# A change to a kernel

A Trainium2 kernel in raw Bass. Each change is traced through the code before it is run; then its result is given, and at the end why.

## The inputs

From the reference program:

~~~python
D_MODEL = 2048
BATCH = 1
SEQ = 256
DEPTH = 1
GRID_W = 64
N_MIXERS = 3
NORM_EPS = 1e-6
NEG_INF = -1e30
DA_HEADS = 8
DA_HEAD_DIM = 128
DA_WIDTH = DA_HEADS * 2 * DA_HEAD_DIM
DA_Q_BLOCK = 128
GLA_HEADS = 4
GLA_KEY_DIM = D_MODEL // 2
GLA_VAL_DIM = D_MODEL
GLA_DK = GLA_KEY_DIM // GLA_HEADS
GLA_DV = GLA_VAL_DIM // GLA_HEADS
GLA_GATE_RANK = 16
GLA_TAU = 16.0
GLA_CHUNK = 64
NA_HEADS = 64
NA_HEAD_DIM = 32
NA_WIDTH = NA_HEADS * NA_HEAD_DIM
NA_ROWS = 8
NA_COLS = 16
MOE_GROUPS = 4
MOE_EXPERTS_PER_GROUP = 8
MOE_EXPERTS = MOE_GROUPS * MOE_EXPERTS_PER_GROUP
MOE_TOP_K = 2
MOE_D_FF = 512
MOE_BLOCK = 128
kernel_name = "hybrid_diffattn_gla_natten_hmoe_encoder"
~~~

The reference program's inputs, by name, type and shape:

~~~text
x: float32 [1, 256, 2048]
c: float32 [1, 2048]
ada_w: float32 [1, 2048, 12288]
ada_b: float32 [1, 12288]
norm1_g: float32 [1, 2048]
norm2_g: float32 [1, 2048]
router_g_w: float32 [1, 2048, 4]
router_g_b: float32 [1, 4]
router_e_w: float32 [1, 2048, 32]
router_e_b: float32 [1, 32]
moe_w_gu: float32 [1, 32, 2048, 1024]
moe_w_d: float32 [1, 32, 512, 2048]
da_w_in: float32 [1, 2048, 6144]
da_w_out: float32 [1, 2048, 2048]
da_lam_q1: float32 [1, 128]
da_lam_k1: float32 [1, 128]
da_lam_q2: float32 [1, 128]
da_lam_k2: float32 [1, 128]
da_subln_g: float32 [1, 256]
gla_w_in: float32 [0, 2048, 6176]
gla_gate_w2_f: float32 [0, 16, 1024]
gla_gate_b_f: float32 [0, 1024]
gla_gate_w2_b: float32 [0, 16, 1024]
gla_gate_b_b: float32 [0, 1024]
gla_norm_g: float32 [0, 512]
gla_w_out: float32 [0, 2048, 2048]
na_w_in: float32 [0, 2048, 6144]
na_rpb: float32 [0, 64, 15, 31]
na_w_out: float32 [0, 2048, 2048]
final_g: float32 [2048]
~~~

## The kernel

This version passes the check below. Parts that the changes do not touch are left out, as marked.

~~~python
import math
from contextlib import ExitStack
import concourse.bass as bass
from concourse import mybir
P = 128
T = 256
TT = T // P
D = 2048
KT = D // P
HEADS, HD = 8, 128
VD = 2 * HD
EXPERTS, GROUPS, PER_GROUP = 32, 4, 8
FF = 512
FT = FF // P
SLOTS = 32
QUAD = 4
MAIN = EXPERTS // QUAD
EXTRA = 16
ITEMS = EXPERTS + EXTRA
EPS = 1e-6
LAM_INIT = 0.8 - 0.6 * math.exp(-0.3 * 0)
RING = 6
CH = 4096
# ... lines 24 to 32 left out
        self.engine, self.sem, self.base, self.n = engine, sem, 0, 0
# ... lines 34 to 37 left out
    def start_loop(self, turn, per_turn):
        self.before, self.per_turn = self.base + self.n, per_turn
        self.base, self.n = turn * per_turn + self.before, 0
    def end_loop(self, turns):
        assert self.n == self.per_turn, (self.n, self.per_turn)
        self.base, self.n = self.before + turns * self.per_turn, 0
def encoder_layer(nc, x, c, ada_w, ada_b, norm1_g, norm2_g, router_g_w, router_g_b, router_e_w, router_e_b,
# ... lines 45 to 47 left out
    ALU, ACT, AX = mybir.AluOpType, mybir.ActivationFunctionType, mybir.AxisListType
    X = AX.X
    ctx = ExitStack()
    with ctx:
        def sb(name, shape, dt=f32):
            return ctx.enter_context(nc.sbuf_tensor(name, shape, dt))
        def sem(name):
            return ctx.enter_context(nc.semaphore(name))
        ring = sb("ring", [P, RING, CH])
# ... lines 57 to 60 left out
        held = sb("held", [P, CH])
        ident = sb("ident", [P, P])
        ones = sb("ones", [P, P])
        before = sb("before", [P, P])
# ... lines 65 to 74 left out
        stat = sb("stat", [P, 48])
        x_tok = region_a[:].rearrange("p (a d) -> p a d", a=TT)
        attn_t = region_a[:].rearrange("p (k t) -> p k t", k=KT)
        y_acc = x_tok
        h_t = region_b[:].rearrange("p (k t) -> p k t", k=KT)
        x_res = region_b[:].rearrange("p (a d) -> p a d", a=TT)
# ... lines 81 to 84 left out
        final_gain = ada_ring[:, 0, :]
# ... lines 86 to 106 left out
        o_items = carve(0, D)
        gate2 = carve(2048, D)
        sel = carve(4096, TT, QUAD, SLOTS)
        sel_w = carve(4352, TT, QUAD, SLOTS)
        sel_t = carve(4608, TT, P)
        hid_s = [carve(4864 + 128 * i, P) for i in range(4)]
        hid_t = carve(5376, FT, SLOTS)
        y_tmp = carve(5504, TT, T)
        rank1 = carve(6016, TT, ITEMS)
        weight = carve(6112, TT, ITEMS)
# ... lines 117 to 127 left out
        extra_i = sb("extra_i", [P, EXTRA + 1], i32)
        psum = ctx.enter_context(nc.psum_tensor("psum", [P, 8, 512], f32))
        B_Q, B_K, B_V, B_S, B_AT, B_O, B_MOD = 0, 1, 2, 3, 5, 6, 7
        EARLY = ((0, 0), (0, 1), (1, 2), (0, 2), (1, 0), (1, 1))
        EARLY_STEP = (0, 0, 1, 2, 3, 4)
        EARLY_BANK = (B_Q, B_K, B_S + 1, B_V, B_AT, B_O)
        B_LOGIT = 2
        OUT_BANK = (B_Q, B_K, B_AT, B_O, B_S, B_S + 1, B_AT, B_O)
        GATE1_BANK = (B_V, B_S, B_S + 1, B_MOD)
        B_G, B_GU, B_HT, B_D = 0, 4, 5, 6
# ... lines 138 to 140 left out
        ssq, rstd = stat[:, 0:2], stat[:, 2:4]
# ... lines 142 to 147 left out
        ssq8 = stat[:, 26:42].rearrange("p (a b) -> p a b", a=2)
        w_loaded = [sem(f"w_loaded{i}") for i in range(RING)]
        spare_loaded = [sem(f"spare_loaded{i}") for i in range(len(SPARE))]
        w_used = sem("w_used")
        ada_loaded = [sem(f"ada_loaded{i}") for i in range(ADA_CH)]
        ada_used = sem("ada_used")
        vecs_loaded, x_loaded, router_loaded, x_again = map(sem, ("vecs_loaded", "x_loaded", "router_loaded",
                                                                  "x_again"))
        consts_step, consts_ready = sem("consts_step"), sem("consts_ready")
        dist_ready, spare_ready = sem("dist_ready"), sem("spare_ready")
        dve_step, act_step = sem("dve_step"), sem("act_step")
        vecs_transposed, cols_ready = sem("vecs_transposed"), sem("cols_ready")
        silu_exp = sem("silu_exp")
        lam_prod, lam_summed, lam_exp = sem("lam_prod"), sem("lam_summed"), sem("lam_exp")
        x_squared, x_mean, x_root, x_scaled = map(sem, ("x_squared", "x_mean", "x_root", "x_scaled"))
        x_transposed, x_copied = sem("x_transposed"), sem("x_copied")
        mod_summed, mod_ready = sem("mod_summed"), sem("mod_ready")
        a1_ready, h_ready = sem("a1_ready"), sem("h_ready")
        qkv_ready = sem("qkv_ready")
        s_done, s_read, max_ready, e_done, a_ready = map(sem, ("s_done", "s_read", "max_ready", "e_done", "a_ready"))
# ... lines 168 to 173 stand in the diff
        x1_transposed, x1_copied, logits_added, router_scaled, bias_spread, y_started = map(
            sem, ("x1_transposed", "x1_copied", "logits_added", "router_scaled", "bias_spread", "y_started"))
        shifted, route_exp, assigned, ranked, tables_ready = map(
            sem, ("shifted", "route_exp", "assigned", "ranked", "tables_ready"))
        selw_ready, counted = sem("selw_ready"), sem("counted")
        sel_ready, selt_done, selt_copied, gathered, items_ready = map(
            sem, ("sel_ready", "selt_done", "selt_copied", "gathered", "items_ready"))
# ... lines 181 to 188 stand in the diff
        def w_gu(e):
            return moe_w_gu[0, bass.ds(e, 1), :, :].rearrange("e (c p kk) n -> p (e c) (kk n)", p=P, kk=2)
        def w_d(e):
            return moe_w_d[0, bass.ds(e, 1), :, :].rearrange("e (j p kk) n -> p (e j) (kk n)", p=P, kk=2)
        def hidden_tiles(rows):
            return rows.rearrange("p (two j q kk) -> p two j kk q", two=2, j=2, kk=2)
# ... lines 195 to 199 left out
        def moe_slot(m, j):
            return moe_at(m, j) % RING
        def moe_loads(m, j):
            return m + (moe_at(m, j) // RING + 1)
        def slot_free(m, j):
            if not isinstance(m, int):
                return m * RING + (MOE_CH0 + j - RING + 1)
            last = moe_at(m, j) + RING * (m - 1)
# ... lines 208 to 213 stand in the diff
            m, j = SPARE[i]
            for half, dst in enumerate(spare_halves[i]):
                at = 2 * j + half
                queue.dma_start(dst.rearrange("p (c x) -> p c x", c=1), w_gu(m)[:, at:at + 1, :])\
                    .then_inc(spare_loaded[i], 16)
        def spare_gu(i, k, n):
# ... lines 220 to 229 left out
        def _(sp):
# ... lines 231 to 234 left out
            sp.dma_start(raw_adab[0:32, :], ada_b[0, 0:2 * D].rearrange("(k p) -> k p", p=P)).then_inc(vecs_loaded, 16)
            sp.dma_start(raw_pairs[0:32, :], ada_b[0, 2 * D:].rearrange("(c q) -> c q", q=VD)).then_inc(vecs_loaded, 16)
            sp.dma_start(raw_pairs[32:40, :], norm2_g[0].rearrange("(c q) -> c q", q=VD)).then_inc(vecs_loaded, 16)
            sp.dma_start(x_tok, x[0].rearrange("(a p) d -> p a d", p=P)).then_inc(x_loaded, 16)
            def load_head(h, par):
                for j in range(3):
                    sp.wait_ge(w_used, h * 3 + (j - RING + 1))
                    sp.dma_start(slot16(3 * par + j), w_in[:, :, bass.ds(h * VD + D * j, VD)])\
                        .then_inc(w_loaded[3 * par + j], 16)
            for n, (h, j) in enumerate(EARLY):
                sp.wait_ge(ada_used, ADA_CH * EARLY_STEP[n] + 1)
                sp.dma_start(slot16(n), w_in[:, :, h * VD + D * j:(h + 1) * VD + D * j]).then_inc(w_loaded[n], 16)
# ... lines 247 to 257 left out
            sp.dma_start(router_b[:, 0:GROUPS], router_g_b[0:1, :].to_broadcast([P, GROUPS])).then_inc(router_loaded, 16)
            sp.dma_start(router_b[:, GROUPS:],
                         router_e_b[0:1, :].to_broadcast([P, EXPERTS])).then_inc(router_loaded, 16)
            for ch in range(OUT_CH):
                n = QKV_CH + ch
                sp.wait_ge(w_used, n - RING + 1)
                sp.dma_start(slot16(n % RING), w_out[:, :, VD * ch:VD * (ch + 1)]).then_inc(w_loaded[n % RING], 16)
                if ch == 5:
                    load_spare(sp, 3)
                    sp.wait_ge(o_done, HEADS)
                    sp.wait_ge(ada_used, 24 * ADA_CH)
# ... lines 269 to 277 stand in the diff
                    s = moe_slot(m, j)
                    if j < 4:
                        sp.dma_start(ring[:, s, :].rearrange("p (c x) -> p c x", c=2),
                                     gu[:, 2 * j:2 * j + 2, :]).then_inc(w_loaded[s], 16)
                    else:
                        sp.dma_start(ring[:, s, :].rearrange("p (j x) -> p j x", j=1),
                                     dn[:, j - 4:j - 3, :]).then_inc(w_loaded[s], 16)
            load_item(0, 0)
            sp.wait_ge(w_used, MOE_CH0)
# ... lines 287 to 294 stand in the diff
                with sp.Fori(0, EXTRA // QUAD) as g:
# ... lines 296 to 310 stand in the diff
            nc.gpsimd.memset(ones[:], 1.0).then_inc(consts_ready, 1)
            step.link(nc.gpsimd.memset(ident[:], 0.0))
            nc.gpsimd.affine_select(out=ident[:], in_=ident[:], compare_op=ALU.not_equal, fill=1.0, base=0,
                                    pattern=[[-1, P]], channel_multiplier=1).then_inc(consts_ready, 1)
            step.link(nc.gpsimd.memset(before[:], 0.0))
            nc.gpsimd.affine_select(out=before[:], in_=before[:], compare_op=ALU.is_ge, fill=1.0, base=0,
# ... lines 317 to 321 left out
            def load_ada(b, early=False):
                for j in range(ADA_CH):
                    if not (isinstance(b, int) and b == 0):
                        gp.wait_ge(ada_used, b * ADA_CH + (j - ADA_CH + 1))
                    n = ADA_BLK // 2 if early else ADA_BLK
                    dst = ada_ring[:, j, :].rearrange("p (k n) -> p k n", k=4)
                    for i in range(ADA_BLK // n):
                        gp.dma_start(dst[:, :, n * i:n * (i + 1)],
                                     w_ada[:, 4 * j:4 * j + 4, bass.ds(b * n + D * i, n)]).then_inc(ada_loaded[j], 16)
# ... lines 331 to 335 left out
            gp.wait_ge(ada_used, 24 * ADA_CH)
            gp.wait_ge(mod_ready, 12)
# ... lines 338 to 340 left out
            gp.wait_ge(w_used, QKV_CH)
            gp.dma_start(x_res, x[0].rearrange("(a p) d -> p a d", p=P)).then_inc(x_again, 16)
            gp.wait_ge(w_used, MOE_CH0 + RING + 1)
            gp.wait_ge(mod_ready, 24)
            nc.gpsimd.tensor_tensor(diag, ident[:].unsqueeze(1).to_broadcast([P, KT, P]),
                                    mod[:, G2:G2 + KT].unsqueeze(2).to_broadcast([P, KT, P]), ALU.mult)\
                .then_inc(diag_ready, 1)
            gp.wait_ge(gate_spread, 8)
# ... lines 349 to 354 stand in the diff
            pe.wait_ge(vecs_loaded, 176)
            pe.wait_ge(consts_ready, 4)
            nc.tensor.transpose(psum[:, B_MOD, 0:54], raw_vecs[0:54, :], ident[0:54, 0:54])\
                .then_inc(vecs_transposed, 1)
            nc.tensor.transpose(psum[:, B_MOD, 128:160], raw_adab[0:32, :], ident[0:32, 0:32])
            for kk in range(2):
                last = nc.tensor.transpose(psum[:, B_MOD, 256 + 128 * kk:296 + 128 * kk],
                                           raw_pairs[0:40, :].rearrange("p (q kk) -> p kk q", kk=2)[:, kk, :],
                                           ident[0:40, 0:40])
            last.then_inc(vecs_transposed, 1)
            pe.wait_ge(lam_prod, 1)
            mm(psum[:, B_O, 0:2], ones[:], lam_tmp[:, 0:2], start=True, stop=True).then_inc(lam_summed, 1)
            def sum_mod(b, par):
# ... lines 368 to 372 left out
                for j in range(4):
                    natural = isinstance(b, int) and b < 8
                    cols = acc[:, par, P * j:P * (j + 1)] if natural else feature_pair(acc[:, par, :], j)
                    last = mm(psum[:, B_MOD, 4 * par + j:4 * par + j + 1], cols, ones[:, 0:1], start=True, stop=True)
                last.then_inc(mod_summed, 1)
            sum_mod(0, 0)
            for r in range(8):
# ... lines 380 to 383 left out
                for k in (2 * r, 2 * r + 1):
                    for a in range(TT):
                        at = (k % 2) * T + a * P
                        last = nc.tensor.transpose(psum[:, r % 4, at:at + P], x_tok[:, a, P * k:P * (k + 1)], ident[:])
                last.then_inc(x_transposed, 1)
            def scores(h, par):
# ... lines 390 to 393 left out
                for a in range(TT):
                    if not (isinstance(h, int) and h == 0):
                        pe.wait_ge(s_read, h * 2 + (a - 1))
                    for i in range(2):
                        last = mm(psum[:, B_S + a, T * i:T * (i + 1)], q_t[:, par, i, P * a:P * (a + 1)],
                                  k_t[:, par, i, :], start=True, stop=True)
                    last.then_inc(s_done, 1)
            def transpose_probs(h):
# ... lines 402 to 405 left out
                for a in range(TT):
                    pe.wait_ge(a_ready, h * 2 + (a + 1))
                    for kk in range(TT):
                        at = (TT * a + kk) * P
                        last = nc.tensor.transpose(psum[:, B_AT, at:at + P], prob[:, a, 0, P * kk:P * (kk + 1)],
                                                   ident[:])
                last.then_inc(at_done, 1)
            def attend(h, par):
# ... lines 414 to 416 left out
                for a in range(TT):
                    for kk in range(TT):
                        last = mm(psum[:, B_O, VD * a:VD * (a + 1)], prob_t[:, a, kk, :], v_tok[:, par, kk, :],
# ... lines 420 to 529 left out
            def transpose_x1(ch):
# ... lines 531 to 533 left out
                for k in range(2):
                    for a in range(TT):
                        at = k * T + a * P
                        last = nc.tensor.transpose(psum[:, ch % 2, at:at + P], feature_pair(x_res[:, a, :], 2 * ch + k),
                                                   ident[:])
                last.then_inc(x1_transposed, 1)
            def add_logits(ch):
# ... lines 541 to 543 left out
                for a in range(TT):
                    for k in range(2):
                        last = mm(psum[:, B_LOGIT, 36 * a:36 * (a + 1)], x1_t[:, ch % 2, k, P * a:P * (a + 1)],
                                  router_wa[:, 2 * ch + k, :], start=ch == 0 and a == 0 and k == 0,
                                  stop=ch == OUT_CH - 1 and k == 1, skip_group_check=True)
                last.then_inc(logits_added, 1)
# ... lines 550 to 556 left out
            for ch in range(2, OUT_CH):
# ... lines 558 to 561 left out
                if ch == 2:
                    pe.wait_ge(gate_ready, 4)
                    pe.wait_ge(router_loaded, 96)
                    for k in range(KT):
                        last = mm(psum[:, B_MOD, 0:36], mod[:, SH2 + k:SH2 + k + 1].to_broadcast([P, P]),
                                  router_w[:, k, :], start=k == 0, stop=k == KT - 1)
                    last.then_inc(bias_spread, 1)
                    transpose_x1(0)
                transpose_x1(ch - 1)
                add_logits(ch - 2)
            add_logits(OUT_CH - 2)
            transpose_x1(OUT_CH - 1)
            add_logits(OUT_CH - 1)
            pe.wait_ge(assigned, 1)
            mm(psum[:, B_HT, 0:32], before[:], chosen[:, 0, :], start=True, stop=True)
            mm(psum[:, B_HT, 32:64], before[:], chosen[:, 1, :], start=True, stop=False)
# ... lines 578 to 584 stand in the diff
                def gather(q):
                    for kk in range(4):
                        for a in range(TT):
                            k = 4 * q + kk
# ... lines 589 to 594 stand in the diff
                    for j in range(4):
                        s = moe_slot(m, j)
                        spare = SPARE.index((i, j)) if first and (i, j) in SPARE else None
                        if i == 0 and j < 3:
                            gather(j + 1)
                        if spare is not None:
                            pe.wait_ge(spare_loaded[spare], 32)
# ... lines 602 to 607 left out
                        for kk in range(4):
                            k = 4 * j + kk
                            w = hidden_tiles(ring[:, s, 2 * FF * kk:2 * FF * (kk + 1)])
                            for n in range(4):
                                last = mm(psum[32 * n:32 * n + 32, B_GU, 0:256].rearrange("p (a b) -> p a b", a=2),
                                          x_items[:, k, SLOTS * i:SLOTS * (i + 1)],
                                          w[:, :, n // 2, n % 2, :] if spare is None else spare_gu(spare, kk, n),
# ... lines 615 to 621 stand in the diff
                            pe.wait_ge(ht_copied, g * QUAD)
                        for a in range(TT):
                            last = nc.tensor.transpose(psum[:, B_HT, P * a:P * (a + 1)],
                                                       sel_w[:, a, :, :].rearrange("p a b -> p (a b)"), ident[:])
                        last.then_inc(selt_done, 1)
                    pe.wait_ge(hid_ready, m + 1)
                    if i == 0:
# ... lines 629 to 634 stand in the diff
                        s = moe_slot(m, j)
                        w = ring[:, s, :].rearrange("p (k n f) -> p k n f", k=2, n=4)
                        pe.wait_ge(w_loaded[s], moe_loads(m, j) * 16)
                        for kk in range(2):
                            k = 2 * (j - 4) + kk
                            for n in range(4):
                                last = mm(psum[32 * n:32 * n + 32, B_D + i % 2, :], hid_t[:, k, :], w[:, kk, n, :],
                                          start=k == 0, stop=k == FT - 1)
                        last.then_inc(w_used, 1)
# ... lines 644 to 651 left out
                for a in range(TT):
                    for n in range(4):
                        if first:
                            pe.wait_ge(o_gated, n + 1)
                        else:
                            pe.wait_ge(o_ready, g * 4 * QUAD + (4 * QUAD - 3 + n))
                        if a:
                            pe.wait_ge(y_added, g * 8 + (n + 1))
                        mm(psum[:, B_G + n, :], sel_t[:, a, :], o_items[:, 512 * n:512 * (n + 1)],
                           start=True, stop=True).then_inc(y_done, 1)
# ... lines 662 to 675 stand in the diff
            act.wait_ge(cols_ready, 1)
            A(silu_c[:], vcols[:, C_G:C_G + KT], ACT.Exp, scale=-1.0).then_inc(silu_exp, 1)
            act.wait_ge(lam_summed, 1)
            A(lam_tmp[:, 2:4], psum[:, B_O, 0:2], ACT.Exp).then_inc(lam_exp, 1)
            act.wait_ge(x_loaded, 16)
            for a in range(TT):
                A(region_b[:, D * a:D * (a + 1)], x_tok[:, a, :], ACT.Square,
                  accum_out=ssq[:, a:a + 1]).then_inc(x_squared, 1)
            act.wait_ge(x_mean, 1)
            A(rstd, rstd, ACT.Sqrt).then_inc(x_root, 1)
            for r in range(8):
                act.wait_ge(x_transposed, r + 1)
                A(region_b[:, 512 * r:512 * (r + 1)], psum[:, r % 4, :], ACT.Copy).then_inc(x_copied, 1)
            def exps(h):
                for a in range(TT):
                    act.wait_ge(max_ready, h * 2 + (a + 1))
                    for i in range(2):
                        A(prob[:, a, i, :], prob[:, a, i, :], ACT.Exp, bias=neg_max[:, a, i:i + 1],
                          accum_out=den[:, a, i:i + 1]).then_inc(e_done, 1)
            def copy_qkv(h, par, j):
                dst = (q_t, k_t, v_tok)[j][:, par, :, :].rearrange("p a b -> p (a b)")
                n = EARLY.index((h, j)) if isinstance(h, int) and h < 2 else None
                act.wait_ge(w_used, h * 3 + (j + 1) if n is None else n + 1)
                A(dst, psum[:, B_Q + j if n is None else EARLY_BANK[n], :], ACT.Copy,
                  scale=HD ** -0.5 if j == 0 else 1.0).then_inc(qkv_ready, 1)
            def copy_probs(h):
                act.wait_ge(at_done, h + 1)
                A(prob_t.rearrange("p a b c -> p (a b c)"), psum[:, B_AT, :], ACT.Copy).then_inc(at_copied, 1)
            def norm_out(h):
                act.wait_ge(o_done, h + 1)
                for a in range(TT):
                    A(o_norm[:, a, :], psum[:, B_O, VD * a:VD * (a + 1)], ACT.Square,
                      accum_out=osq[:, a:a + 1]).then_inc(o_squared, 1)
                act.wait_ge(o_mean, h + 1)
                A(omid, omid, ACT.Sqrt).then_inc(o_root, 1)
                act.wait_ge(o_rstd, h + 1)
                for a in range(TT):
                    A(o_norm[:, a, :], psum[:, B_O, VD * a:VD * (a + 1)], ACT.Copy,
                      scale=omid[:, a:a + 1]).then_inc(o_normed, 1)
            def copy_out(h):
                act.wait_ge(ot_done, h + 1)
                for half in range(2):
                    A(attn_t[:, bass.ds(h * 2 + half, 1), :].rearrange("p a b -> p (a b)"),
                      psum[:, B_AT, T * half:T * (half + 1)], ACT.Copy,
                      scale=vcols[:, SUB_G + half:SUB_G + half + 1]).then_inc(ot_copied, 1)
# ... lines 721 to 745 left out
            def keep_gate1(n, b):
                act.wait_ge(gate_spread, n + 1)
                A(paired(gate1[:, 512 * n:512 * (n + 1)]), by_tile(psum[:, b, :]), ACT.Copy).then_inc(gate_ready, 1)
# ... lines 749 to 753 left out
            for ch in range(OUT_CH):
                act.wait_ge(x1_ready, ch + 1)
                for a in range(TT):
                    if ch + a:
                        act.wait_ge(x1_squared, TT * ch + a)
                    A(junk, x_res[:, a, VD * ch:VD * (ch + 1)], ACT.Square,
                      accum_out=ssq8[:, a, ch:ch + 1]).then_inc(x1_squared, 1)
# ... lines 761 to 766 left out
            A(rstd, rstd, ACT.Sqrt).then_inc(x1_root, 1)
            act.wait_ge(shifted, 1)
            A(rt_exp_in, rt_exp_in, ACT.Exp).then_inc(route_exp, 1)
            act.wait_ge(shifted, 2)
            A(rt_gap, rt_gap, ACT.Exp).then_inc(route_exp, 1)
            def keep_spread(vec, first_spread, as_pairs):
                for n in range(4):
                    act.wait_ge(gate_spread, first_spread + n)
                    dst, src = vec[:, 512 * n:512 * (n + 1)], psum[:, B_G + n, :]
# ... lines 776 to 782 stand in the diff
                    A(hid_s[0], psum[:, B_GU, 0:P], ACT.Exp, scale=-1.0).then_inc(gate_exp, 1)
# ... lines 784 to 789 stand in the diff
                        act.wait_ge(w_used, MOE_CH0 + RING + 2)
                        A(region_a[:], region_b[:], ACT.Copy).then_inc(y_started, 1)
                        keep_spread(gate2, 5, True)
                    if first and i == 2:
                        keep_spread(final_gain, 9, False)
# ... lines 795 to 818 stand in the diff
            v.memset(stat[:, 42:45], 1.0).then_inc(spare_ready, 1)
            step = Chain(dve, dve_step)
            dve.wait_ge(vecs_transposed, 2)
            v.tensor_copy(vcols[:], psum[:, B_MOD, 0:54]).then_inc(cols_ready, 1)
            step.link(v.tensor_copy(adab[:], psum[:, B_MOD, 128:160]))
            v.tensor_copy(pairs[:].rearrange("p (c kk) -> p kk c", kk=2),
                          psum[:, B_MOD, 256:512].rearrange("p (kk c) -> p kk c", kk=2)[:, :, 0:40]).then_inc(cols_ready, 1)
# ... lines 826 to 840 left out
            def ada_chunk(b, par, j):
# ... lines 842 to 844 left out
                for kk in range(4):
                    k = 4 * j + kk
                    w = ada_ring[:, j, ADA_BLK * kk:ADA_BLK * (kk + 1)]
                    if k == 0:
                        ins = v.tensor_scalar(acc[:, par, :], w, silu_c[:, k:k + 1], None, ALU.mult)
                    else:
                        ins = v.scalar_tensor_tensor(out=acc[:, par, :], in0=w, scalar=silu_c[:, k:k + 1],
# ... lines 852 to 854 left out
                ins.then_inc(ada_used, 1)
# ... lines 856 to 860 left out
            def keep_first(b):
                par, at = b % 2, slice(2 * b, 2 * b + 2)
# ... lines 863 to 1007 left out
            def outer(dst, per_expert):
                for a in range(TT):
                    ins = v.tensor_tensor(dst[:, a, :].rearrange("p (g e) -> p g e", g=GROUPS),
# ... lines 1011 to 1020 left out
            n_over, counts, first, upto = rt_n
# ... lines 1022 to 1035 left out
            def plan_further_items():
# ... lines 1037 to 1040 left out
                src, dst = n_over, upto
                for sh in (1, 2, 4, 8, 16):
                    step.link(v.tensor_copy(dst[:, 0:sh], src[:, 0:sh]))
                    step.link(v.tensor_tensor(dst[:, sh:], src[:, sh:], src[:, 0:EXPERTS - sh], ALU.add))
                    src, dst = dst, (first if dst is upto else upto)
# ... lines 1046 to 1060 left out
                for a in range(TT):
                    pick(item_b, rank1[:, a, 0:EXPERTS])
                    step.link(v.scalar_tensor_tensor(out=rank1[:, a, EXPERTS:], in0=item_a, scalar=-float(SLOTS),
                                                     in1=item_b, op0=ALU.mult, op1=ALU.add))
                    pick(weight[:, a, EXPERTS:], weight[:, a, 0:EXPERTS])
                step.link(v.tensor_scalar_add(first, slot_no[:], -1.0))
                pick(item_b, first)
                step.link(v.tensor_copy(extra_i[:, 0:EXTRA], item_b))
                step.link(v.tensor_scalar(item_a[:, 0:4], item_no[:, 0:4], float(QUAD), upto[:, EXPERTS - 1:EXPERTS],
                                          ALU.mult, ALU.is_lt))
# ... lines 1071 to 1080 stand in the diff
                    ins = v.tensor_scalar(sel[:, a, :, :], sel_w[:, a, :, :], rstd[:, a:a + 1], None, ALU.mult)
                    if a < TT - 1:
                        step.link(ins)
                ins.then_inc(sel_ready, 1)
                dve.wait_ge(sel_ready, g + 1)
                for q in range(4):
                    ks = slice(4 * q, 4 * q + 4)
                    dve.wait_ge(gathered, g * 4 + (q + 1))
                    step.link(v.tensor_tensor(x_items[:, ks, :],
                                              psum[:, B_G + q, :].rearrange("p (k s) -> p k s", k=4),
                                              a2[:, ks].unsqueeze(2).to_broadcast([P, 4, P]), ALU.mult))
                    v.tensor_tensor(x_items[:, ks, :], x_items[:, ks, :],
                                    mod[:, SH2 + 4 * q:SH2 + 4 * q + 4].unsqueeze(2).to_broadcast([P, 4, P]), ALU.add)\
                        .then_inc(items_ready, 1)
# ... lines 1095 to 1113 stand in the diff
                        o, src = o_items[32 * i:32 * i + 32, cols], psum[32 * n:32 * n + 32, B_D + i % 2, :]
                        if first_group:
                            v.tensor_copy(o, src).then_inc(o_ready, 1)
                        else:
                            v.tensor_tensor(o, src, gate2[32 * n:32 * n + 32, cols], ALU.mult).then_inc(o_ready, 1)
                    if first_group and i == 2:
                        plan_further_items()
                if first_group:
                    dve.wait_ge(gate_ready, 12)
                    dve.wait_ge(o_ready, 4 * QUAD)
                    for n in range(4):
                        cols = slice(512 * n, 512 * (n + 1))
# ... lines 1126 to 1128 left out
                for a in range(TT):
                    for n in range(4):
                        at = 4 * a + n
                        cols = slice(512 * n, 512 * (n + 1))
                        dve.wait_ge(y_done, g * 8 + (at + 1))
                        v.tensor_tensor(y_acc[:, a, cols], y_acc[:, a, cols], psum[:, B_G + n, :], ALU.add)\
# ... lines 1135 to 1167 stand in the diff
def kernel(**inputs):
    import numpy as _np
    import concourse.bacc as _bacc
    from concourse import mybir as _mybir
    from concourse.bass_utils import run_bass_kernel_spmd as _run
    nc = _bacc.Bacc("TRN2", target_bir_lowering=False, num_devices=1)
# ... lines 1174 to 1182 left out
~~~

## The check

Each version is built for the chip and then run in the instruction-level simulator with its race detector on. The run must end, and the outputs must be finite and agree with the reference within bounds. A version can fail by a data race, a semaphore race, a deadlock, NaN or inf, wrong values, a read of memory that it has not written, or a refusal by the build. The simulator fills memory that was never written with NaN and refuses most reads of bytes that still belong to an earlier tile. The race detector takes semaphore waits and drains, with what follows from them, as order. Queue order serves between TensorE's matmuls and transposes, except in the row-tile case below; on another engine it does not order a compute instruction's write after an earlier compute instruction's read, whatever the distance. It also counts as data races, when nothing orders them, two engines on one PSUM bank and 32-partition quadrant, reads included; two matmuls from different row tiles of one tiling mode into one bank and quadrant; and two Pool instructions in which different Q7 cores both read or both write the same 16 partitions, the cores being counted from each operand's start partition. A wait on an engine's compute instruction covers its earlier compute instructions. Most reads of SBUF or PSUM bytes last written under another tensor's name are refused, padding included.

## Change 1, to the kernel above

~~~diff
--- before.py
+++ after.py
@@ -168,6 +168,10 @@
         at_done, at_copied, o_done, o_squared, o_mean, o_root, o_rstd, o_normed, ot_done, ot_copied = map(
             sem, ("at_done", "at_copied", "o_done", "o_squared", "o_mean", "o_root", "o_rstd", "o_normed",
                   "ot_done", "ot_copied"))
+        four_ready, four_turned, four_kept = sem("four_ready"), sem("four_turned"), sem("four_kept")
+        last_d, last_o, part_squared, part_gained, scaled = map(
+            sem, ("last_d", "last_o", "part_squared", "part_gained", "scaled"))
+        last_loaded = [sem(f"last_loaded{i}") for i in range(3)]
         diag_ready, gate_spread, gate_ready = sem("diag_ready"), sem("gate_spread"), sem("gate_ready")
         y_read, x1_ready, x1_squared = sem("y_read"), sem("x1_ready"), sem("x1_squared")
         x1_mean, x1_root = sem("x1_mean"), sem("x1_root")
@@ -181,8 +185,8 @@
         gate_exp, hid_ready, ht_done, ht_copied, o_ready, o_gated, y_done, y_added = map(
             sem, ("gate_exp", "hid_ready", "ht_done", "ht_copied", "o_ready", "o_gated",
                   "y_done", "y_added"))
-        x2_ready, x2_squared, x2_mean, x2_root, out_ready, stored, fin_step = map(
-            sem, ("x2_ready", "x2_squared", "x2_mean", "x2_root", "out_ready", "stored", "fin_step"))
+        x2_ready, x2_mean, x2_root, out_ready, stored, fin_step = map(
+            sem, ("x2_ready", "x2_mean", "x2_root", "out_ready", "stored", "fin_step"))
         w_in = da_w_in[0].rearrange("(k p) n -> p k n", p=P)
         w_out = da_w_out[0].rearrange("(k p) n -> p k n", p=P)
         w_ada = ada_w[0].rearrange("(k p) n -> p k n", p=P)
@@ -208,6 +212,21 @@
             read = {RING * i + moe_at(i, k): MOE_CH0 + RING * i + k + 1
                     for i in range(m + 1) for k in range(RING) if (i, k) not in SPARE}
             return read.get(last, last + 1)
+        LAST = EXPERTS - 1
+        LAST_COLS = ((0, 1024), (1024, 1536), (1536, 2048))
+        SCALED = 1024
+        def last_down(i):
+            lo, hi = LAST_COLS[i]
+            s, at = ((moe_slot(None, 4), 0), (moe_slot(None, 5), 0), (moe_slot(None, 5), CH // 2))[i]
+            return ring[:, s, at:at + FT * (hi - lo)].rearrange("p (k n) -> p k n", k=FT)
+        def last_block(q, k):
+            i = (0, 0, 1, 2)[q]
+            at = 512 * q - LAST_COLS[i][0]
+            return last_down(i)[:, k, at:at + 512]
+        o_last = held[:, 0:D].rearrange("p (q n) -> p q n", q=4)
+        four, four_t = (held[:, D + TT * P * i:D + TT * P * (i + 1)].rearrange("p (a b) -> p a b", a=TT)
+                        for i in range(2))
+        sq_junk = held[:, D + 512:D + 1024]
         spare_halves = ((o_items, ada_ring[:, 1, :]), (gate2, ada_ring[:, 3, :]), (region_a[:, 0:D], region_a[:, D:]),
                         (held[:, 0:D], held[:, D:]))
         def load_spare(queue, i):
@@ -269,9 +288,9 @@
                     sp.wait_ge(gate_spread, 4)
                     load_spare(sp, 0)
                     load_spare(sp, 1)
-            def load_item(m, e):
+            def load_item(m, e, down=True):
                 gu, dn = w_gu(e), w_d(e)
-                for j in range(RING):
+                for j in range(RING if down else 4):
                     if isinstance(m, int) and (m, j) in SPARE:
                         continue
                     sp.wait_ge(w_used, slot_free(m, j))
@@ -287,8 +306,7 @@
             load_spare(sp, 2)
             load_item(1, 1)
             load_item(2, 2)
-            with sp.Fori(3, EXPERTS) as m:
-                load_item(m, m)
+            load_item(3, 3)
             sp.wait_ge(tables_ready, 1)
             extra_groups = sp.value_load(extra_i[0:1, EXTRA:EXTRA + 1], min_val=0, max_val=EXTRA // QUAD)
             with sp.If(extra_groups > 0):
@@ -296,15 +314,31 @@
                     with sp.If(g < extra_groups):
                         for j in range(QUAD):
                             e = sp.value_load(extra_i[0:1, bass.ds(g * QUAD + j, 1)], min_val=0, max_val=EXPERTS - 1)
-                            load_item(g * QUAD + (EXPERTS + j), e)
+                            load_item(g * QUAD + (QUAD + j), e)
                     sp.end_ifs()
             sp.end_ifs()
-            for a in range(TT):
-                for half in range(2):
-                    cols = slice(D // 2 * half, D // 2 * (half + 1))
-                    sp.wait_ge(out_ready, 2 * a + half + 1)
-                    sp.dma_start(out[0, P * a:P * (a + 1), cols], x_res[:, a, cols]).then_inc(stored, 16)
-            sp.wait_ge(stored, 32 * TT)
+            with sp.Fori(QUAD, LAST) as e:
+                load_item(extra_groups * QUAD + e, e)
+            m = extra_groups * QUAD + LAST
+            load_item(m, LAST, down=False)
+            dn = moe_w_d[0, LAST, :, :].rearrange("(j p kk) n -> p j kk n", p=P, kk=2)
+            for i, (lo, hi) in enumerate(LAST_COLS):
+                sp.wait_ge(w_used, slot_free(m, (4, 5, 5)[i]))
+                dst = last_down(i).rearrange("p (j kk) n -> p j kk n", kk=2)
+                for j in range(2):
+                    sp.dma_start(dst[:, j, :, :], dn[:, j, :, lo:hi]).then_inc(last_loaded[i], 16)
+            def store(a, lo, hi):
+                sp.dma_start(out[0, P * a:P * (a + 1), lo:hi], x_res[:, a, lo:hi]).then_inc(stored, 16)
+            sp.wait_ge(out_ready, 1)
+            store(0, 0, SCALED)
+            sp.wait_ge(scaled, 1)
+            store(1, 0, 1536)
+            sp.wait_ge(out_ready, 2)
+            sp.wait_ge(scaled, 2)
+            store(0, SCALED, D)
+            sp.wait_ge(out_ready, 3)
+            store(1, 1536, D)
+            sp.wait_ge(stored, 64)
         @block.gpsimd
         def _(gp):
             step = Chain(gp, consts_step)
@@ -349,6 +383,14 @@
             nc.gpsimd.tensor_tensor(diag, ident[:].unsqueeze(1).to_broadcast([P, KT, P]),
                                     vcols[:, F_G:F_G + KT].unsqueeze(2).to_broadcast([P, KT, P]), ALU.mult)\
                 .then_inc(diag_ready, 1)
+            gp.wait_ge(tables_ready, 1)
+            extra_groups = gp.value_load(extra_i[0:1, EXTRA:EXTRA + 1], min_val=0, max_val=EXTRA // QUAD)
+            for q in range(3):
+                cols = slice(512 * q, 512 * (q + 1))
+                gp.wait_ge(y_added, extra_groups * 8 + (8 * MAIN + 2 * q + 2))
+                nc.gpsimd.tensor_tensor(x_res[:, :, cols], y_acc[:, :, cols],
+                                        final_gain[:, cols].unsqueeze(1).to_broadcast([P, TT, 512]), ALU.mult)\
+                    .then_inc(part_gained, 1)
         @block.tensor
         def _(pe):
             mm = nc.tensor.matmul
@@ -578,7 +620,7 @@
             mm(psum[:, B_HT, 32:64], ones[:], chosen[:, 0, :], start=False, stop=True).then_inc(ranked, 1)
             mm(psum[:, B_D + 1, 0:32], ones[:], chosen[:, 0, :], start=True, stop=False)
             mm(psum[:, B_D + 1, 0:32], ones[:], chosen[:, 1, :], start=False, stop=True).then_inc(counted, 1)
-            def moe_group(g, first=False):
+            def moe_group(g, first=False, tail=False):
                 pe.wait_ge(sel_ready, g + 1)
                 if not first:
                     pe.wait_ge(y_added, g * 8)
@@ -589,6 +631,29 @@
                             last = mm(psum[:, B_G + q, P * kk:P * (kk + 1)], feature_pair(x_res[:, a, :], k),
                                       sel[:, a, :, :].rearrange("p a b -> p (a b)"), start=a == 0, stop=a == TT - 1)
                     last.then_inc(gathered, 1)
+                def add_early(n):
+                    pe.wait_ge(o_ready, g * 4 * QUAD + (4 * (QUAD - 2) + n + 1))
+                    for a in range(TT):
+                        p = TT * n + a
+                        if p >= 4:
+                            pe.wait_ge(y_added, g * 8 + (p - 3))
+                        mm(psum[:, B_G + p % 4, :], sel_t[0:96, a, :], o_items[0:96, 512 * n:512 * (n + 1)],
+                           start=True, stop=True).then_inc(y_done, 1)
+                def last_products(q):
+                    pe.wait_ge(last_loaded[(0, 0, 1, 2)[q]], 32)
+                    if q >= 2:
+                        pe.wait_ge(last_o, q - 1)
+                    for k in range(FT):
+                        last = mm(psum[32 * k:32 * k + 32, B_D + q % 2, :], hid_t[:, k, :], last_block(q, k),
+                                  start=True, stop=True)
+                    last.then_inc(last_d, 1)
+                def add_last(q):
+                    pe.wait_ge(last_o, q + 1)
+                    for a in range(TT):
+                        p = 8 + TT * q + a
+                        pe.wait_ge(y_added, g * 8 + (p - 3))
+                        mm(psum[:, B_G + p % 4, :], four_t[:, a, :], o_last[:, q, :], start=True, stop=True)\
+                            .then_inc(y_done, 1)
                 gather(0)
                 for i in range(QUAD):
                     m = g * QUAD + i
@@ -615,7 +680,15 @@
                                           start=k == 0, stop=k == KT - 1)
                         if j < 3:
                             last.then_inc(w_used, 1)
+                            if tail and i == QUAD - 1:
+                                add_early(j)
                     last.then_inc(w_used, 1)
+                    if tail and i == QUAD - 1:
+                        pe.wait_ge(four_ready, 1)
+                        for a in range(TT):
+                            last = nc.tensor.transpose(psum[:, B_HT, T + P * a:T + P * (a + 1)], four[:, a, :], ident[:])
+                        last.then_inc(four_turned, 1)
+                        add_early(3)
                     if i == 0:
                         pe.wait_ge(selw_ready, g + 1)
                         if not first:
@@ -629,6 +702,16 @@
                         pe.wait_ge(selt_copied, g + 1)
                     nc.tensor.transpose(psum[:, B_HT, 0:P], hid_s[3], ident[:]).then_inc(ht_done, 1)
                     pe.wait_ge(ht_copied, m + 1)
+                    if tail and i == QUAD - 1:
+                        last_products(0)
+                        last_products(1)
+                        pe.wait_ge(four_kept, 1)
+                        add_last(0)
+                        add_last(1)
+                        for q in (2, 3):
+                            last_products(q)
+                            add_last(q)
+                        return
                     if not (first and i < 2):
                         pe.wait_ge(o_ready, m * 4 - 4)
                     for j in (4, 5):
@@ -662,14 +745,15 @@
             moe_group(0, first=True)
             pe.wait_ge(tables_ready, 1)
             extra_groups = pe.value_load(extra_i[0:1, EXTRA:EXTRA + 1], min_val=0, max_val=EXTRA // QUAD)
-            with pe.Fori(1, MAIN) as g:
-                moe_group(g)
             with pe.If(extra_groups > 0):
                 with pe.Fori(0, EXTRA // QUAD) as g:
                     with pe.If(g < extra_groups):
-                        moe_group(g + MAIN)
+                        moe_group(g + 1)
                     pe.end_ifs()
             pe.end_ifs()
+            with pe.Fori(1, MAIN - 1) as g:
+                moe_group(extra_groups + g)
+            moe_group(extra_groups + (MAIN - 1), tail=True)
         @block.scalar
         def _(act):
             A = nc.scalar.activation
@@ -776,7 +860,7 @@
                     if as_pairs:
                         dst, src = paired(dst), by_tile(src)
                     A(dst, src, ACT.Copy).then_inc(gate_ready, 1)
-            def moe_group(g, first=False):
+            def moe_group(g, first=False, tail=False):
                 for i in range(QUAD):
                     m = g * QUAD + i
                     act.wait_ge(w_used, m * RING + (MOE_CH0 + 4))
@@ -784,6 +868,9 @@
                     if i == 0:
                         act.wait_ge(selt_done, g + 1)
                         A(sel_t.rearrange("p a b -> p (a b)"), psum[:, B_HT, 0:T], ACT.Copy).then_inc(selt_copied, 1)
+                    if tail and i == QUAD - 1:
+                        act.wait_ge(four_turned, 1)
+                        A(four_t.rearrange("p a b -> p (a b)"), psum[:, B_HT, T:2 * T], ACT.Copy).then_inc(four_kept, 1)
                     act.wait_ge(ht_done, m + 1)
                     A(hid_t.rearrange("p a b -> p (a b)"), psum[:, B_HT, 0:P], ACT.Copy).then_inc(ht_copied, 1)
                     if first and i == 1:
@@ -795,24 +882,30 @@
             moe_group(0, first=True)
             act.wait_ge(tables_ready, 1)
             extra_groups = act.value_load(extra_i[0:1, EXTRA:EXTRA + 1], min_val=0, max_val=EXTRA // QUAD)
-            with act.Fori(1, MAIN) as g:
-                moe_group(g)
             with act.If(extra_groups > 0):
                 with act.Fori(0, EXTRA // QUAD) as g:
                     with act.If(g < extra_groups):
-                        moe_group(g + MAIN)
+                        moe_group(g + 1)
                     act.end_ifs()
             act.end_ifs()
+            with act.Fori(1, MAIN - 1) as g:
+                moe_group(extra_groups + g)
+            moe_group(extra_groups + (MAIN - 1), tail=True)
             act.wait_ge(spare_ready, 1)
             A(stat[:, 44:45], stat[:, 43:44], ACT.Sqrt).then_inc(act_step, 1)
-            act.wait_ge(y_added, extra_groups * 8 + (MAIN * 8 - 4))
-            A(x_res[:, 0, :], y_acc[:, 0, :], ACT.Square, accum_out=ssq[:, 0:1]).then_inc(x2_squared, 1)
+            for q in range(4):
+                for a in range(TT):
+                    act.wait_ge(y_added, extra_groups * 8 + (MAIN * 8 + TT * q + a + 1))
+                    if q + a:
+                        act.wait_ge(part_squared, TT * q + a)
+                    A(sq_junk, y_acc[:, a, 512 * q:512 * (q + 1)], ACT.Square,
+                      accum_out=ssq8[:, a, q:q + 1]).then_inc(part_squared, 1)
             act.wait_ge(x2_mean, 1)
-            A(rstd[:, 0:1], rstd[:, 0:1], ACT.Sqrt).then_inc(x2_root, 1)
-            act.wait_ge(x2_ready, 1)
-            A(x_res[:, 1, :], y_acc[:, 1, :], ACT.Square, accum_out=ssq[:, 1:2]).then_inc(x2_squared, 1)
-            act.wait_ge(x2_mean, 2)
-            A(rstd[:, 1:2], rstd[:, 1:2], ACT.Sqrt).then_inc(x2_root, 1)
+            A(rstd, rstd, ACT.Sqrt).then_inc(x2_root, 1)
+            act.wait_ge(fin_step, 1)
+            act.wait_ge(part_gained, 3)
+            A(x_res[:, 1, 0:1536], x_res[:, 1, 0:1536], ACT.Copy, scale=rstd[:, 1:2]).then_inc(scaled, 1)
+            A(x_res[:, 0, SCALED:1536], x_res[:, 0, SCALED:1536], ACT.Copy, scale=rstd[:, 0:1]).then_inc(scaled, 1)
         @block.vector
         def _(dve):
             v = nc.vector
@@ -1071,10 +1164,10 @@
                 step.link(v.reduce_sum(item_b[:, 0:1], item_a[:, 0:4], X))
                 v.tensor_copy(extra_i[:, EXTRA:EXTRA + 1], item_b[:, 0:1]).then_inc(tables_ready, 1)
                 dve.wait_ge(tables_ready, 1)
-            def moe_group(g, first_group=False):
+            def moe_group(g, tab, first_group=False, tail=False):
                 wide4 = [P, QUAD, SLOTS]
                 for a in range(TT):
-                    r = rank1[:, a, bass.ds(g * QUAD, QUAD)]
+                    r = rank1[:, a, bass.ds(tab * QUAD, QUAD)]
                     step.link(v.tensor_tensor(sel_w[:, a, :, :], slot_no[:].unsqueeze(1).to_broadcast(wide4),
                                               r.unsqueeze(2).to_broadcast(wide4), ALU.is_equal))
                 for a in range(TT):
@@ -1095,19 +1188,57 @@
                 if first_group:
                     weigh()
                 for a in range(TT):
-                    w = weight[:, a, bass.ds(g * QUAD, QUAD)]
+                    w = weight[:, a, bass.ds(tab * QUAD, QUAD)]
                     ins = v.tensor_tensor(sel_w[:, a, :, :], sel_w[:, a, :, :], w.unsqueeze(2).to_broadcast(wide4),
                                           ALU.mult)
                     if a < TT - 1:
                         step.link(ins)
                 ins.then_inc(selw_ready, 1)
+                if tail:
+                    dve.wait_ge(selw_ready, g + 1)
+                    for a in range(TT):
+                        ins = v.tensor_copy(four[:, a, :].rearrange("p (r s) -> p r s", r=4),
+                                            sel_w[:, a, QUAD - 1:QUAD, :].to_broadcast([P, 4, SLOTS]))
+                    ins.then_inc(four_ready, 1)
+                def add_early(n):
+                    for a in range(TT):
+                        p = TT * n + a
+                        cols = slice(512 * n, 512 * (n + 1))
+                        dve.wait_ge(y_done, g * 8 + (p + 1))
+                        v.tensor_tensor(y_acc[:, a, cols], y_acc[:, a, cols], psum[:, B_G + p % 4, :], ALU.add)\
+                            .then_inc(y_added, 1)
+                def keep_last(q):
+                    dve.wait_ge(last_d, q + 1)
+                    v.tensor_tensor(o_last[:, q, :], psum[:, B_D + q % 2, :], gate2[:, 512 * q:512 * (q + 1)], ALU.mult)\
+                        .then_inc(last_o, 1)
+                def add_last(q):
+                    for a in range(TT):
+                        p = 8 + TT * q + a
+                        cols = slice(512 * q, 512 * (q + 1))
+                        dve.wait_ge(y_done, g * 8 + (p + 1))
+                        v.tensor_tensor(y_acc[:, a, cols], y_acc[:, a, cols], psum[:, B_G + p % 4, :], ALU.add)\
+                            .then_inc(y_added, 1)
                 for i in range(QUAD):
                     m = g * QUAD + i
+                    if tail and i == QUAD - 1:
+                        for n in range(3):
+                            add_early(n)
                     dve.wait_ge(gate_exp, m + 1)
                     step.link(v.tensor_scalar_add(hid_s[1], hid_s[0], 1.0))
                     step.link(v.reciprocal(hid_s[2], hid_s[1]))
                     step.link(v.tensor_tensor(hid_s[1], hid_s[2], psum[:, B_GU, 0:P], ALU.mult))
                     v.tensor_tensor(hid_s[3], hid_s[1], psum[:, B_GU, P:2 * P], ALU.mult).then_inc(hid_ready, 1)
+                    if tail and i == QUAD - 1:
+                        add_early(3)
+                        keep_last(0)
+                        keep_last(1)
+                        dve.wait_ge(y_added, g * 8 + 8)
+                        add_last(0)
+                        add_last(1)
+                        for q in (2, 3):
+                            keep_last(q)
+                            add_last(q)
+                        return
                     dve.wait_ge(w_used, m * RING + (MOE_CH0 + 6))
                     for n in range(4):
                         cols = slice(512 * n, 512 * (n + 1))
@@ -1135,33 +1266,35 @@
                             .then_inc(y_added, 1)
                 dve.wait_ge(y_added, g * 8 + 8)
                 v.memset(stat[:, 42:43], 0.0)
-            moe_group(0, first_group=True)
+            moe_group(0, 0, first_group=True)
             per_group = TT + (TT - 1) + 4 + (TT - 1) + 3 * QUAD
             extra_groups = dve.value_load(extra_i[0:1, EXTRA:EXTRA + 1], min_val=0, max_val=EXTRA // QUAD)
-            with dve.Fori(1, MAIN) as g:
-                step.start_loop(g - 1, per_group)
-                moe_group(g)
-            step.end_loop(MAIN - 1)
             with dve.If(extra_groups > 0):
                 with dve.Fori(0, EXTRA // QUAD) as g:
                     with dve.If(g < extra_groups):
                         step.start_loop(g, per_group)
-                        moe_group(g + MAIN)
+                        moe_group(g + 1, g + MAIN)
                     dve.end_ifs()
             dve.end_ifs()
             step.end_loop(0)
-            v.memset(stat[:, 45:46], 0.0).then_inc(x2_ready, 1)
+            with dve.Fori(1, MAIN - 1) as g:
+                step.start_loop(extra_groups + (g - 1), per_group)
+                moe_group(extra_groups + g, g)
+            step.end_loop(0)
+            step.start_loop(extra_groups + (MAIN - 2), per_group)
+            moe_group(extra_groups + (MAIN - 1), MAIN - 1, tail=True)
+            dve.wait_ge(part_squared, 4 * TT)
+            v.reduce_sum(ssq, ssq8[:, :, 0:4], X).then_inc(x2_ready, 1)
+            dve.wait_ge(x2_ready, 1)
+            v.tensor_scalar(rstd, ssq, 1.0 / D, EPS, ALU.mult, ALU.add).then_inc(x2_mean, 1)
+            dve.wait_ge(x2_root, 1)
+            v.reciprocal(rstd, rstd).then_inc(fin_step, 1)
+            dve.wait_ge(fin_step, 1)
+            dve.wait_ge(part_gained, 3)
+            v.tensor_scalar(x_res[:, 0, 0:SCALED], x_res[:, 0, 0:SCALED], rstd[:, 0:1], None, ALU.mult).then_inc(out_ready, 1)
             for a in range(TT):
-                dve.wait_ge(x2_squared, a + 1)
-                v.tensor_scalar(rstd[:, a:a + 1], ssq[:, a:a + 1], 1.0 / D, EPS, ALU.mult, ALU.add)\
-                    .then_inc(x2_mean, 1)
-                dve.wait_ge(x2_root, a + 1)
-                v.reciprocal(rstd[:, a:a + 1], rstd[:, a:a + 1]).then_inc(fin_step, 1)
-                dve.wait_ge(fin_step, a + 1)
-                for half in range(2):
-                    cols = slice(D // 2 * half, D // 2 * (half + 1))
-                    v.scalar_tensor_tensor(out=x_res[:, a, cols], in0=y_acc[:, a, cols], scalar=rstd[:, a:a + 1],
-                                           in1=final_gain[:, cols], op0=ALU.mult, op1=ALU.mult).then_inc(out_ready, 1)
+                v.scalar_tensor_tensor(out=x_res[:, a, 1536:], in0=y_acc[:, a, 1536:], scalar=rstd[:, a:a + 1],
+                                       in1=final_gain[:, 1536:], op0=ALU.mult, op1=ALU.mult).then_inc(out_ready, 1)
 _INS = ['x', 'c', 'ada_w', 'ada_b', 'norm1_g', 'norm2_g', 'router_g_w', 'router_g_b', 'router_e_w', 'router_e_b',
         'moe_w_gu', 'moe_w_d', 'da_w_in', 'da_w_out', 'da_lam_q1', 'da_lam_k1', 'da_lam_q2', 'da_lam_k2',
         'da_subln_g', 'final_g']
~~~

### Trace

1. Hunks in order.
   - Semaphores: adds four_ready/four_turned/four_kept, last_d, last_o, part_squared, part_gained, scaled and last_loaded[3]; drops x2_squared.
   - Helpers: last_down views into two ring slots; o_last = held[0:2048], four = held[2048:2304], four_t = held[2304:2560], sq_junk = held[2560:3072].
   - SP: load_item gains down=; extra items load before items 4..31; the last down weights go in three parts; four stores.
   - GpSimd: multiplies y_acc by final_gain into x_res for q = 0..2.
   - PE: add_early, last_products and add_last on banks 0-3 and 6/7; four is transposed into bank B_HT = 5, columns 256:512; extra groups run before main ones.
   - ACT: copies four_t out of bank 5; eight Squares; scaling of x_res parts.
   - DVE: tab argument, four, early and last adds, new ending.

2. Group numbering. With E extra groups, run order is g = 0, then 1..E (tab = MAIN..), then E+1..E+6 (tab 1..6), then the tail g = E+7 (tab 7). SP uses m = 4..4E+3 for extras, then 4E+e for e = 4..30, then 4E+31. For E = 0 the tail covers m = 28..31, and for E = 1 it covers m = 32..35. Both sides agree. Chain turns: extras use 0..E-1, the main Fori uses E..E+5, the tail uses E+6. These are contiguous, so the dve_step values stay consistent.

3. Tail counts. y_added stands at 8g on entry. Early adds p = 0..7 bring it to 8g+8, last adds p = 8..15 to 8g+16. ACT's `MAIN * 8 + TT * q + a + 1` at q = 0, a = 0 is E*8+65; with g = E+7, p = 8 yields 8E+56+9 = 8E+65. The GpSimd wait at q = 2 is 8E+70, which is p = 13, the second tile of block 2. Both match.

4. Does reuse of banks 0-3 collide with DVE? p = 0..3 write banks whose gathered contents DVE read before producing item 2's o_ready, and add_early(0) waits o_ready 16g+9. p = 4 waits y_added 8g+1 (bank 0 drained), p = 8 waits 8g+5, p = 15 waits 8g+12. Each wait covers the previous reader of that bank.

5. Do banks 6 and 7 collide? `add_early(3)` waits o_ready 16g+12, so all copies of items 0..2 are done before last_products(0) and (1). q = 2 waits last_o 1 and q = 3 waits last_o 2. Each k writes quadrant k from a full K = 128 contraction, so these are column tiles. The bank is fully written before `keep_last` reads it after last_d.

6. Values of the last item. Row 32k+s of o_last holds the partial product of hidden tile k for slot s, times gate2. `four` repeats item 3's slot weights in four blocks, so the four_t product sums the four partials. The early product takes rows 0:96 of sel_t and o_items, items 0..2. The arithmetic is complete. four is written after selw_ready g+1, and PE reads it after four_ready.

7. Bank 5 in the tail at i = 3. PE executes `pe.wait_ge(four_ready, 1)`, two transposes into `psum[:, B_HT, T + P * a:...]` with four_turned, then add_early(3), then `pe.wait_ge(hid_ready, m + 1)`, then `nc.tensor.transpose(psum[:, B_HT, 0:P], hid_s[3], ident[:])`. ACT executes the Exp with gate_exp, then `act.wait_ge(four_turned, 1)` and `A(four_t..., psum[:, B_HT, T:2 * T], ACT.Copy).then_inc(four_kept, 1)`. Both touch bank 5 on all four quadrants, at disjoint columns.

8. Question: does anything make the hid transpose follow ACT's four_t copy? hid_ready m+1 comes from DVE, whose chain starts at `dve.wait_ge(gate_exp, m + 1)`. That increment belongs to the Exp, which ACT issues before the copy, so it says nothing about the copy. `pe.wait_ge(selt_copied, g + 1)` is under `if i == 0:` and was already met. add_early(3) waits o_ready and y_added, both DVE increments; DVE takes nothing from ACT later than gate_exp in that stretch. `pe.wait_ge(ht_copied, m + 1)` stands after the transpose. `pe.wait_ge(four_kept, 1)` stands after last_products(1), also too late. No line orders the two.

9. The reverse order is missing too: ACT's four_turned wait does not cover the later hid transpose. The Trainium skill's PSUM page says TensorE write against ScalarE read on one bank and quadrant collides even at disjoint columns. The stated check counts that as a data race. The i = 0 path shows the contrast: there selt_copied stands before the transpose.

10. Is the four transpose itself safe against earlier ACT reads of bank 5? Item 2's hid copy was covered by ht_copied of the previous m. That side closes.

11. The ending. GpSimd overwrites x_res only after y_added past the tail's gather. ACT scales x_res[:,1,0:1536] and [:,0,1024:1536] after part_gained 3 and fin_step; DVE writes [:,0,0:1024] after part_gained 3, and columns 1536: alone. Regions are disjoint. out_ready 2 and 3 and scaled 1 and 2 cover each store, and stored 64 equals four stores of 16. sq_junk rewrites wait on part_squared. ssq8 sums columns 0:4 after part_squared 8.

12. Ring space for the last weights: last_down(0) takes 4*1024 = 4096 elements, the other two 2048 each in one slot. slot_free of chunks 4 and 5 guards them, and each last_loaded reaches 32 from two DMAs. Some slot arithmetic is in lines left out; no printed count disagrees.

13. Weighing: counts, values and the ending hold on the printed lines. The fault is the unordered pair in bank 5, PE's hid_s[3] transpose against ACT's four_t copy, present in the single tail group on every run whatever E is. Deadlock is not indicated, since every wait has an earlier producer. The forecast is a data race of the PSUM bank kind.

Verdict before the run: it fails with a data race (chance of passing: 6 in 100).

### Result

The version failed with a data race.

~~~text
PsumBankConflict: PSUM bank conflict (core 0): PE WRITE(psum) and the earlier Activation READ(psum) both use PSUM bank 5, partitions 0-31, and nothing orders them: the earlier instruction is Activation instruction #261 and engine PE is only synchronized with Activation instructions through #260.
Prior Instruction I-4656 : ACT Activation wait:S[four_turned]>=1 out=[dt.float32@held_set+2304:[[4096, 128], [1, 256]]] in=[dt.float32@psum_set+2816:[[4096, 128], [1, 256]], 0, 1, 0] func=ActivationFunctionType.Copy  update:S[four_kept]++1
Current Instruction I-4085 :  PE Matmult wait:S[hid_ready]>=R[PE_tmp_3728] out=[dt.float32@psum_set+2560:[[4096, 128], [1, 128]]] in=[dt.float32@ident_set:[[128, 128], [1, 128]], dt.float32@arena_set+5248:[[6656, 128], [1, 128]]] start_tensor_calc=True stop_tensor_calc=True is_transpose=True tile_size=(128, 128) tile_position=(0, 0)  update:S[ht_done]++1
~~~

## Trying a fix

Step 8 already found this fault. Activation #261 is the `four_t` copy reading `psum[:, B_HT, T:2 * T]` at offset 2816; PE I-4085, waiting only on `hid_ready`, is the `hid_s[3]` transpose at 2560, same bank 5. PE must meet `four_kept` before that transpose, so the wait moves up.

~~~diff
--- before.py
+++ after.py
@@ -701,4 +701,6 @@
                     if i == 0:
                         pe.wait_ge(selt_copied, g + 1)
+                    if tail and i == QUAD - 1:
+                        pe.wait_ge(four_kept, 1)
                     nc.tensor.transpose(psum[:, B_HT, 0:P], hid_s[3], ident[:]).then_inc(ht_done, 1)
                     pe.wait_ge(ht_copied, m + 1)
@@ -706,5 +708,4 @@
                         last_products(0)
                         last_products(1)
-                        pe.wait_ge(four_kept, 1)
                         add_last(0)
                         add_last(1)
~~~

With `four_kept` met first, the transpose follows the copy's read of bank 5. ACT issues that copy before `act.wait_ge(ht_done, m + 1)` and needs only `four_turned`, which PE has already raised, so no deadlock arises. `add_last` still comes after the wait. The remaining risk is a second fault in the tail's adds, the ending or the ring arithmetic of left-out lines; the printed counts agree, so passing is likely. Chance of passing: 86 in 100.

The patched version passed the check.

The pass confirms that `four_kept` before the `hid_s[3]` transpose closes the bank 5 pair, and that no second fault shows in the simulator; the patched version was not run on a chip. The patch cures the fault and gives up only the overlap of that transpose with the copy. `last_products(0)` already followed the copy through `ht_copied`, so the move adds no order there.

## Why change 1 failed

The deciding rule is in the check and in the Trainium skill's PSUM page: two engines on one bank and quadrant must be ordered, even at disjoint columns. Before the change ACT's `moe_group` copied only `sel_t` and `hid_t` out of bank 5, guarded by `selt_copied` and the previous item's `ht_copied`. On a chip an overlap could raise a collision error and give wrong reads; whether these overlap was not run.

The trace in hindsight. The forecast was right, and steps 7 and 8 decided it. Step 11 is wrong in one clause: the values it lists do not cover each store, since the first one, `store(0, 0, SCALED)`, is covered by `out_ready` 1; the code has that wait, so nothing follows from the slip. The failing run settles the pair in bank 5. The pass of the patched version, which differs only in where the `four_kept` wait stands, agrees in the simulator with steps 2 to 6 and 12 and with the rest of step 11 on counts, banks and stores. Step 12 rested partly on slot arithmetic in left-out lines. The trace named no second fault.

To carry over. When a change adds another transpose and copy in free columns of a PSUM bank already in use, check that the next TensorE write to the same bank and quadrants is ordered after the new copy. A wait on the copy's own semaphore, or on that of a later compute instruction of the copying engine, gives that order, directly or through another engine; a semaphore fed only by an earlier instruction of that engine does not.
